# Two-layer trunk: state-space mixer, differential attention and two gated FFNs

A Trainium2 kernel in raw Bass, and a series of changes to it. Each change is traced through the code, then its result is given.

Weights stream through two slots in numbered units that count on across all phases. SP loads a unit into `raw`, ScalarE copies its high half to `w_hi`, GpSimd subtracts to get the low half in `w_lo` (VectorE does this for some units), and TensorE forms three products per chunk. The semaphores `hi_made`, `lo_made` and `unit_done` hold running unit counts, so a wait names `ph.U0 + j` plus an offset, and `raw_in` counts 16 for each load of its slot. A `raw` slot is refilled only after the unit two before it is split, and a `w_hi` slot only after that unit's products. VectorE empties the accumulator banks in `MIX` and the FFN up phases (ScalarE does so in the out phases), runs the convolutions and recurrences, and orders its own dependent steps through `dve_done`, whose count `ch` and `ch.loop` track across `Fori` loops. ScalarE supplies activations, and SP broadcasts the scanned decays back from DRAM.

## The inputs

The reference program's inputs, by name, type and shape:

~~~text
x: float32 [1, 512, 1024]
ssm_w_in: float32 [1, 1024, 6176]
ssm_conv_w: float32 [1, 4, 4096]
ssm_conv_b: float32 [1, 4096]
ssm_dt_bias: float32 [1, 32]
ssm_A_log: float32 [1, 32]
ssm_D: float32 [1, 32]
ssm_norm_g: float32 [1, 2048]
ssm_w_out: float32 [1, 2048, 1024]
attn_w_qkv: float32 [1, 1024, 3072]
attn_lambda_q1: float32 [1, 64]
attn_lambda_k1: float32 [1, 64]
attn_lambda_q2: float32 [1, 64]
attn_lambda_k2: float32 [1, 64]
attn_subln_g: float32 [1, 128]
attn_w_out: float32 [1, 1024, 1024]
norm_mix_pre: float32 [2, 1024]
norm_mix_post: float32 [2, 1024]
norm_ffn_pre: float32 [2, 1024]
norm_ffn_post: float32 [2, 1024]
ffn_w_up: float32 [2, 1024, 5632]
ffn_conv_w: float32 [2, 3, 5632]
ffn_conv_b: float32 [2, 5632]
ffn_w_down: float32 [2, 2816, 1024]
~~~

## The kernel

This version passes the check below. Parts that the changes do not touch are left out, as marked.

~~~python
import math
from contextlib import ExitStack, contextmanager
import numpy as np
import concourse.bass as bass
from concourse import mybir
F32 = mybir.dt.float32
F32R = mybir.dt.float32r
ALU = mybir.AluOpType
ACT = mybir.ActivationFunctionType
AX = mybir.AxisListType
P = 128
S = 512
NB = S // P
D = 1024
KC = D // P
DI = 2 * D
YC = DI // P
NG, HG, HD = 8, 4, 64
HS = NG * HG
SSM_T, FFN_T = 4, 3
NH, DH = 8, 64
DFF = 2816
FC = DFF // P
HU = FC // 2
UW = HU * P
EPS = 1e-6
LAMBDA_INIT = 0.8 - 0.6 * math.exp(-0.3 * 1)
MASKED = -1e30
NORM0 = 0
SSM0 = NORM0 + 8 * KC
SSMW = 4 * (SSM_T + 1) + 4
FFN0 = SSM0 + NG * SSMW
FFNW = 2 * (FFN_T + 1)
SUBLN = FFN0 + 2 * FC * FFNW
DTB = SUBLN + 1
ALOG = DTB + 1
NPAR = ALOG + 1
# ... lines 38 to 57 left out
    def __init__(self, sem):
        self.sem, self.n, self.dyn = sem, 0, 0
# ... lines 60 to 62 left out
    def value(self):
        return self.n + self.dyn
    @contextmanager
    def loop(self, i, start, trips, per):
        first = self.n
        self.dyn = (i - start) * per
        yield
        assert self.n - first == per, (self.n - first, per)
        self.dyn = 0
        self.n = first + per * trips
def trunk(nc, x_in, w_mix, w_sout, w_up0, w_dn0, w_qkv, w_aout, w_up1, w_dn1, params, lam_in, out):
    ctx = ExitStack()
    with ctx:
        MIX, SOUT, UP0, DN0, QKV, AOUT, UP1, DN1 = PH = phases()
        dram_of = dict(zip(PH, (w_mix, w_sout, w_up0, w_dn0, w_qkv, w_aout, w_up1, w_dn1)))
        def sb(name, shape, dt=F32, scope=ctx):
            return scope.enter_context(nc.sbuf_tensor(name, shape, dt))
        def sem(name):
            return ctx.enter_context(nc.semaphore(name))
# ... lines 82 to 109 left out
        with ExitStack() as ssm:
# ... lines 111 to 141 left out
            zs = sb("zs", [P, 2, S], scope=ssm)
            tri = sb("tri", [P, P], scope=ssm)
            dt_tok = sb("dt_tok", [P, NB, HS], scope=ssm)
            nacs = sb("nacs", [P, NB, HS], scope=ssm)
            acs_tok = sb("acs_tok", [P, NB, HS], scope=ssm)
            wdec = sb("wdec", [P, NB, HS], scope=ssm)
            nac_g = sb("nac_g", [P, NB, HG], scope=ssm)
        with ExitStack() as ffn:
            h_hi = sb("h_hi", [P, FC, S], F32R, scope=ffn)
            h_lo = sb("h_lo", [P, FC, S], F32R, scope=ffn)
            ug_f = sb("ug_f", [P, FFN_T - 1 + S], scope=ffn)
            cg = sb("cg", [P, S], scope=ffn)
            cu = sb("cu", [P, S], scope=ffn)
# ... lines 155 to 175 left out
        bank = [ctx.enter_context(nc.psum_tensor(f"bank{i}", [P, S], F32)) for i in range(2)]
        b_norm = ctx.enter_context(nc.psum_tensor("b_norm", [P, S], F32))
        b_x = ctx.enter_context(nc.psum_tensor("b_x", [P, 2, S], F32))
        b_cb = ctx.enter_context(nc.psum_tensor("b_cb", [P, S], F32))
        b_y = ctx.enter_context(nc.psum_tensor("b_y", [P, 2, S], F32))
        scores_in = (b_x, b_y)
        b_tr, b_pv = b_cb, b_norm
        scratch = nc.dram_tensor("scratch", [2, HS, S], F32).ap()
# ... lines 184 to 201 left out
            sem("dt_in"), sem("dt_exp"), sem("al_exp"), sem("acs_ready"), sem("ecs_ready"))
        dtr_ready, tok_ready, tot_ready, dec_in, dec_exp = (
            sem("dtr_ready"), sem("tok_ready"), sem("tot_ready"), sem("dec_in"), sem("dec_exp"))
        silu_ready = sem("silu_ready")
        trb_ready, trx_ready, cb_ready, st_ready, y_ready = (
            sem("trb_ready"), sem("trx_ready"), sem("cb_ready"), sem("st_ready"), sem("y_ready"))
        btok_ready, skip_ready, seg_ready, seg_exp = (
            sem("btok_ready"), sem("skip_ready"), sem("seg_ready"), sem("seg_exp"))
        xw_ready, cbm_ready, prev_ready, m_ready, cs_ready = (
            sem("xw_ready"), sem("cbm_ready"), sem("prev_ready"), sem("m_ready"), sem("cs_ready"))
        y_gated, ysq_ready, ysq_added, y_normed = (
            sem("y_gated"), sem("ysq_ready"), sem("ysq_added"), sem("y_normed"))
        yhi_ready, ylo_ready = sem("yhi_ready"), sem("ylo_ready")
        table_in = sem("table_in")
# ... lines 216 to 219 left out
            sem("a_ready"), sem("tr_ready"), sem("tr_copied"))
        pv_ready, ob_ready, on_ready, ohi_ready, olo_ready = (
            sem("pv_ready"), sem("ob_ready"), sem("on_ready"), sem("ohi_ready"), sem("olo_ready"))
        lam_dots, lam_exps, dist_made = sem("lam_dots"), sem("lam_exps"), sem("dist_made")
        ch = Chain(dve_done)
        N_CONST = 19
        MIX_CHAIN = 4 * (SSM_T - 1) + 11
        ATT_CHAIN = 2 * (4 * 3 + 4)
        order = ["pre0", "group"] + ["post1", "pre1", "post2", "pre2", "head"] + ["post3", "pre3", "post4"]
        norm_no, n = {}, 0
        for name in order:
            norm_no[name] = n
            n += {"group": NG, "head": NH}.get(name, 1)
# ... lines 233 to 236 left out
        def col(c):
            return par[:, bass.ds(c, 1)]
        def slot_of(ph, j):
            return (ph.U0 + j) % 2
        def acc_of(ph, j):
            return bank[(ph.Q0 + j) % 2]
        def load_unit(sp, ph, j, rep):
            slot = slot_of(ph, rep)
            if not (isinstance(j, int) and ph.U0 + j < 2):
                sp.wait_ge(lo_made, ph.U0 + j - 1)
            sp.dma_start(raw[:, slot, 0:ph.width], dram_of[ph][j]).then_inc(raw_in[slot], 16)
        def split_hi(act, ph, j, rep):
            slot, U = slot_of(ph, rep), ph.U0 + j
            act.wait_ge(raw_in[slot], 8 * U + (16 - 8 * slot))
            if not (isinstance(j, int) and U < 2):
                act.wait_ge(unit_done, U - 1)
            nc.scalar.activation(w_hi[:, slot, 0:ph.width], raw[:, slot, 0:ph.width],
                                 ACT.Copy).then_inc(hi_made, 1)
        def split_lo(pool, ph, j, rep):
            slot = slot_of(ph, rep)
            pool.wait_ge(hi_made, ph.U0 + j + 1)
            nc.gpsimd.tensor_tensor(w_lo[:, slot, 0:ph.width], raw[:, slot, 0:ph.width],
                                    w_hi[:, slot, 0:ph.width].bitcast(F32), ALU.subtract).then_inc(lo_made, 1)
        def split_lo_dve(dve, ph, j):
            slot = slot_of(ph, j)
            dve.wait_ge(hi_made, ph.U0 + j + 1)
            nc.vector.tensor_tensor(w_lo[:, slot, 0:ph.width], raw[:, slot, 0:ph.width],
                                    w_hi[:, slot, 0:ph.width].bitcast(F32), ALU.subtract).then_inc(lo_made, 1)
        def ahead(split, eng, ph, j, rep=None):
            if isinstance(j, int) and j >= ph.units:
                k = PH.index(ph) + 1
                if k < len(PH):
                    split(eng, PH[k], j - ph.units, j - ph.units)
            else:
                split(eng, ph, j, j if rep is None else rep)
        def wait_bank(pe, ph, j):
            if isinstance(j, int) and j < 2:
                if ph.prev is not None:
                    pv = ph.prev
                    pe.wait_ge(evac[pv.kind], pv.before[pv.kind] + pv.chunks - 1 + j)
            else:
                pe.wait_ge(evac[ph.kind], ph.before[ph.kind] + j - 1)
        def product(acc, slot, c, hi, lo, first, last):
            wh, wl = w_hi[:, slot, c * P:(c + 1) * P], w_lo[:, slot, c * P:(c + 1) * P]
            nc.tensor.matmul(acc[:], wh, hi, start=first, stop=False)
            nc.tensor.matmul(acc[:], wh, lo, start=False, stop=False)
            return nc.tensor.matmul(acc[:], wl, hi, start=False, stop=last)
        def in_unit(pe, ph, j, rep):
            pe.wait_ge(lo_made, ph.U0 + j + 1)
            wait_bank(pe, ph, j)
            for c in range(KC):
# ... lines 288 to 327 left out
        def norm_before(n):
            return norm_no[[k for k in sum_no if sum_no[k] == n - 1][0]]
# ... lines 330 to 338 left out
        def add_square(pool, name, m, rep):
            n = sum_no[name]
            if isinstance(m, int) and m == KC - 1:
                return
            if isinstance(m, int) and m == 0:
                if n:
                    pool.wait_ge(stat_ready, norm_before(n) + 1)
            else:
                pool.wait_ge(sq_added, (KC - 1) * n + m)
            pool.wait_ge(sq_ready, KC * n + m + 1)
            if isinstance(m, int) and m == 0:
                nc.gpsimd.tensor_copy(ssq[:], sq[:, 0, :]).then_inc(sq_added, 1)
            else:
                nc.gpsimd.tensor_tensor(ssq[:], ssq[:], sq[:, rep % 2, :], ALU.add).then_inc(sq_added, 1)
# ... lines 353 to 363 left out
        GAINS = {0: (None, (0, 0)), 1: ((0, 1), (0, 2)), 2: ((0, 3), (1, 0)), 3: ((1, 1), (1, 2)), 4: ((1, 3), None)}
        POOL_ADDS = {b: (1, 3, 5) for b in range(1, 4)}
# ... lines 366 to 371 left out
        def wait_x_scaled(eng, b):
            wait_x(eng, b, KC - 1)
# ... lines 374 to 412 left out
        def boundary_pool(pool, b, nxt=None):
            def add(m):
                pool.wait_ge(scaled, sum(len(POOL_ADDS[k]) for k in range(1, b)) + POOL_ADDS[b].index(m) + 1)
                nc.gpsimd.tensor_tensor(x[:, m, :], x[:, m, :], mbuf[:, m, :], ALU.add).then_inc(x_new_pool, 1)
            for m in range(KC):
                if b and m in POOL_ADDS[b]:
                    add(m)
                if nxt is not None and m:
                    add_square(pool, f"pre{b}", m - 1, m - 1)
            if nxt is not None:
                pool.wait_ge(lo_made, nxt.U0 + 3)
# ... lines 424 to 473 left out
        def out_chunk_act(act, ph, m, rep, b, units_before):
# ... lines 475 to 477 left out
            nc.scalar.activation(mbuf[:, m, :], acc[:], ACT.Copy).then_inc(evac["out"], 1)
        def out_halves(eng, ph, i, split, chunk, last=False):
            ahead(split, eng, ph, 4 * i + 2, 2)
            ahead(split, eng, ph, 4 * i + 3, 3)
# ... lines 482 to 486 left out
            if not last:
                chunk(2 * i + 1, 1, 4 * i + 4)
        def out_wholes(eng, ph, i, split, chunk, last=False):
            ahead(split, eng, ph, 2 * i + 2, 2)
            chunk(2 * i, 0, 2 * i + 1)
# ... lines 492 to 496 left out
        def out_phase(eng, ph, body, split, chunk):
            n = KC // 2
            body(eng, ph, 0, split, chunk)
            with eng.Fori(1, n - 1) as i:
                body(eng, ph, i, split, chunk)
            body(eng, ph, n - 1, split, chunk, True)
# ... lines 503 to 507 left out
            act.wait_ge(table_in, b)
            out_phase(act, ph, body, split, lambda m, rep, u: out_chunk_act(act, ph, m, rep, b, u))
            boundary_act(act, b, nxt)
        def out_phase_pool(pool, ph, body, b, nxt=None):
            out_phase(pool, ph, body, split_lo, lambda m, rep, u: add_square(pool, f"post{b}", m, rep))
            boundary_pool(pool, b, nxt)
        def conv(dve, ph, j, rep, ug, taps, wcol, dst, n_conv):
            dve.wait_ge(unit_done, ph.U0 + j + 1)
            if not (isinstance(n_conv, int) and n_conv == 0):
                dve.wait_ge(conv_ready, n_conv)
            nc.vector.tensor_tensor(ug[:, taps - 1:taps - 1 + S], acc_of(ph, rep)[:], r_pre[:],
                                    ALU.mult).then_inc(evac["in"], 1)
            dve.wait_ge(evac["in"], ph.before["in"] + j + 1)
            ch(nc.vector.tensor_scalar(dst, ug[:, taps - 1:taps - 1 + S], col(wcol + taps - 1), col(wcol + taps),
                                       ALU.mult, ALU.add))
            for t in range(taps - 1):
                dve.wait_ge(dve_done, ch.value())
                ins = nc.vector.scalar_tensor_tensor(dst, ug[:, t:t + S], col(wcol + t), dst, ALU.mult, ALU.add)
                if t < taps - 2:
                    ch(ins)
            ins.then_inc(conv_ready, 1)
        def mix_y_pe(pe, g):
            pe.wait_ge(m_ready, g)
            pe.wait_ge(cs_ready, g)
            pe.wait_ge(prev_ready, g)
            for jj in range(2):
                for c in range(NB):
                    for half in range(2):
# ... lines 536 to 539 left out
                        if c:
                            last = nc.tensor.matmul(dst, prev[:, c - 1, hh, :],
                                                    cs_t[:, hh, (c - 1) * P:c * P], start=False, stop=True)
            last.then_inc(y_ready, 1)
        def mix_pe(pe, g, skip_x0=False, before=True):
            if not skip_x0:
                in_unit(pe, MIX, 1 + 6 * g, 1)
# ... lines 547 to 556 left out
            if before:
                pe.wait_ge(ysq_added, g)
                pe.wait_ge(btok_ready, g)
                norm_stat(yt[:, 0, :], 1)
            if skip_x0:
# ... lines 562 to 573 left out
            if skip_x0:
                pe.wait_ge(tok_ready, 1)
                nc.tensor.matmul(b_cb[:, 0:NB * HS], last_row[:], acs_tok[:].rearrange("p c h -> p (c h)"),
                                 start=True, stop=True).then_inc(tot_ready, 1)
            if before:
                norm_bcast(pe, norm_no["group"] + g - 1, split=True)
# ... lines 580 to 603 left out
            pe.wait_ge(xw_ready, g + 1)
            pe.wait_ge(btok_ready, g + 1)
            for c in range(NB - 1):
                last = nc.tensor.matmul(b_x[:, c // 2, (c % 2) * 2 * P:(c % 2) * 2 * P + 2 * P], btok[:, c, :],
                                        xdd[:, c, :, :].rearrange("p h d -> p (h d)"), start=True, stop=True)
            last.then_inc(st_ready, 1)
        def mix_act(act, g, first=False, proj=True, before=True, mid=None):
            def silu(dst, src):
                nc.scalar.activation(dst, src, ACT.Silu).then_inc(silu_ready, 1)
            if proj:
                ahead(split_hi, act, MIX, 3 + 6 * g, 3)
                act.wait_ge(conv_ready, 4 * g + 1)
                if before:
                    act.wait_ge(trx_ready, g)
                silu(xc[:, 0, :], cv_s[:])
                if first:
                    act.wait_ge(dt_in, 1)
                    nc.scalar.activation(t_e[:], t_w[:], ACT.Exp).then_inc(dt_exp, 1)
                    nc.scalar.activation(d_ea[:], par[0:HS, ALOG:ALOG + 1], ACT.Exp).then_inc(al_exp, 1)
                ahead(split_hi, act, MIX, 4 + 6 * g, 4)
            if before:
# ... lines 625 to 627 left out
            if proj:
                act.wait_ge(conv_ready, 4 * g + 2)
                silu(xc[:, 1, :], cv_s[:])
                if first:
                    act.wait_ge(acs_ready, 1)
                    nc.scalar.activation(d_z[:], d_acs[:], ACT.Exp).then_inc(ecs_ready, 1)
            if proj:
                ahead(split_hi, act, MIX, 5 + 6 * g, 5)
            if mid is not None:
                mid(0)
            if before:
                norm_root(act, norm_no["group"] + g - 1)
            if mid is not None:
                mid(1)
            if not proj:
                return
            act.wait_ge(conv_ready, 4 * g + 3)
            if before:
                act.wait_ge(cb_ready, g)
            silu(bT[:], cv_s[:])
            ahead(split_hi, act, MIX, 6 + 6 * g, 6)
            act.wait_ge(conv_ready, 4 * g + 4)
            if before:
# ... lines 651 to 653 left out
            for jj in range(2):
                nc.scalar.activation(yt[:, jj, :], xc[:, jj, :], ACT.Copy,
                                     scale=col(SSM0 + SSMW * g + 4 * (SSM_T + 1) + jj)).then_inc(skip_ready, 1)
            ahead(split_hi, act, MIX, 7 + 6 * g, 7)
            act.wait_ge(evac["in"], 6 * g + 6)
            silu(zs[:, 0, :], zs[:, 0, :])
            if first:
                act.wait_ge(dec_in, 1)
                nc.scalar.activation(wdec[:], wdec[:], ACT.Exp).then_inc(dec_exp, 1)
            act.wait_ge(trb_ready, g + 1)
            if before:
                act.wait_ge(st_ready, g)
            nc.scalar.activation(btok[:].rearrange("p c n -> p (c n)"), b_norm[:], ACT.Copy).then_inc(btok_ready, 1)
            act.wait_ge(seg_ready, g + 1)
            nc.scalar.activation(m_t[:], m_t[:], ACT.Exp).then_inc(seg_exp, 1)
            ahead(split_hi, act, MIX, 8 + 6 * g, 8)
            act.wait_ge(evac["in"], 6 * g + 7)
            silu(zs[:, 1, :], zs[:, 1, :])
        def add_y_squares(pool, g):
            pool.wait_ge(ysq_ready, 2 * g)
            nc.gpsimd.tensor_tensor(yt[:, 0, :], yt[:, 0, :], yt[:, 1, :], ALU.add).then_inc(ysq_added, 1)
        def mix_pool(pool, g, first=False):
            for c in range(6):
                ahead(split_lo, pool, MIX, 3 + c + 6 * g, 3 + c)
                if c == 0 and not first:
                    add_y_squares(pool, g)
                if c == 4:
                    pool.wait_ge(silu_ready, 6 * g + 4)
                    pool.wait_ge(ecs_in, 16 * g + 16)
                    if not first:
                        pool.wait_ge(y_ready, g)
                    nc.gpsimd.tensor_tensor(cs_t[:], cT[:, P:S].unsqueeze(1).to_broadcast([P, HG, S - P]),
                                            ecs_bc[:, :, P:S], ALU.mult).then_inc(cs_ready, 1)
        def y_at(k):
            return ybuf[:, k, :]
        def mix_conv(dve, g, c, first):
            if not (first and c == 0):
                dve.wait_ge(silu_ready, 6 * g + c if c else 6 * g - 2)
            conv(dve, MIX, 1 + 6 * g + c, 1 + c, ug_s, SSM_T, SSM0 + SSMW * g + (SSM_T + 1) * c, cv_s[:], 4 * g + c)
        def y_gate_dve(dve, g):
            dve.wait_ge(y_ready, g)
            dve.wait_ge(skip_ready, 2 * g)
            dve.wait_ge(silu_ready, 6 * g)
            for jj in range(2):
                ch(nc.vector.tensor_tensor(yt[:, jj, :], b_y[:, jj, :], yt[:, jj, :], ALU.add))
            for jj in range(2):
                dve.wait_ge(dve_done, ch.value() - 1 + jj)
                nc.vector.tensor_tensor(y_at(2 * g - 2 + jj), yt[:, jj, :], zs[:, jj, :], ALU.mult).then_inc(y_gated, 1)
        def y_norm_dve(dve, g):
            dve.wait_ge(bc_ready, norm_no["group"] + g)
            dve.wait_ge(y_gated, 2 * g)
            dve.wait_ge(ysq_ready, 2 * g)
            for jj in range(2):
                nc.vector.scalar_tensor_tensor(
                    y_at(2 * g - 2 + jj), y_at(2 * g - 2 + jj),
                    col(SSM0 + SSMW * (g - 1) + 4 * (SSM_T + 1) + 2 + jj), b_norm[:],
                    ALU.mult, ALU.mult).then_inc(y_normed, 1)
        def dt_dve(dve):
            def step(ins):
                ch(ins)
                dve.wait_ge(dve_done, ch.value())
            dve.wait_ge(dtv_back, 1)
            step(nc.vector.tensor_copy(t_v[:], b_cb[:, 0:NB * HS]))
            nc.vector.scalar_tensor_tensor(t_w[:], t_v[:], -1.0, t_v[:], ALU.mult, ALU.min).then_inc(dt_in, 1)
            dve.wait_ge(dt_exp, 1)
            step(nc.vector.tensor_scalar(t_p[:], t_e[:], 2.0, None, ALU.add))
            step(nc.vector.reciprocal(t_p[:], t_p[:]))
            step(nc.vector.tensor_tensor(t_z[:], t_e[:], t_p[:], ALU.mult))
            step(nc.vector.tensor_tensor(t_w[:], t_z[:], t_z[:], ALU.mult))
            step(nc.vector.tensor_scalar(t_p[:], t_w[:], 1.0 / 15, None, ALU.mult))
            for k in (13, 11, 9, 7, 5, 3):
                step(nc.vector.scalar_tensor_tensor(t_p[:], t_p[:], 1.0 / k, t_w[:], ALU.add, ALU.mult))
            step(nc.vector.scalar_tensor_tensor(t_p[:], t_p[:], 1.0, t_z[:], ALU.add, ALU.mult))
            step(nc.vector.tensor_scalar(t_v[:], t_v[:], 0.0, None, ALU.max))
            nc.vector.scalar_tensor_tensor(dt_tok[:].rearrange("p c h -> p (c h)"), t_p[:], 2.0, t_v[:],
                                           ALU.mult, ALU.add).then_inc(dt_ready, 1)
        def acs_dve(dve):
            dve.wait_ge(al_exp, 1)
            dve.wait_ge(dt_back, 1)
            ch(nc.vector.tensor_scalar(d_e[:], b_cb[0:HS, :], d_ea[:], -1.0, ALU.mult, ALU.mult))
            dve.wait_ge(dve_done, ch.value())
            for c in range(NB):
                ins = nc.vector.tensor_tensor_scan(d_acs[:, c * P:(c + 1) * P], ones[0:HS, :],
                                                   d_e[:, c * P:(c + 1) * P], 0.0, ALU.mult, ALU.add)
            ins.then_inc(acs_ready, 1)
        def mix_dve(dve, g, first=False, proj=True, before=True, mid=None):
            if proj:
                mix_conv(dve, g, 0, first)
                if first:
                    dt_dve(dve)
            if before:
                y_gate_dve(dve, g)
            if proj:
                mix_conv(dve, g, 1, first)
# ... lines 748 to 759 left out
                                               -1.0, None, ALU.mult))
                    nc.vector.tensor_copy(acs_tok[:].rearrange("p c h -> p (c h)"),
                                          b_cb[:, 0:NB * HS]).then_inc(tok_ready, 1)
            if proj:
                dve.wait_ge(unit_done, 6 * g + 6)
                nc.vector.tensor_tensor(zs[:, 0, :], acc_of(MIX, 5)[:], r_pre[:], ALU.mult).then_inc(evac["in"], 1)
                if first:
                    dve.wait_ge(tot_ready, 1)
                    dve.wait_ge(dve_done, ch.value())
                    nc.vector.tensor_tensor(wdec[:].rearrange("p c h -> p (c h)"), b_cb[:, 0:NB * HS],
                                            nacs[:].rearrange("p c h -> p (c h)"), ALU.add).then_inc(dec_in, 1)
            if before:
                y_norm_dve(dve, g)
            if not proj:
                return
            if not first:
                dve.wait_ge(seg_ready, g)
            ch(nc.vector.tensor_copy(nac_g[:], nacs[:, :, bass.ds(HG * g, HG)]))
            dve.wait_ge(dve_done, ch.value())
            dve.wait_ge(acs_in, 16 * g + 16)
            if not first:
                dve.wait_ge(y_ready, g)
            for hh in range(HG):
                for c in range(NB):
                    ins = nc.vector.tensor_scalar(m_t[:, hh, c * P:(c + 1) * P], acs_bc[:, hh, c * P:(c + 1) * P],
                                                  nac_g[:, c, hh:hh + 1], 0.0, ALU.add, ALU.min)
            ins.then_inc(seg_ready, 1)
            if first:
                dve.wait_ge(dec_exp, 1)
                ch(nc.vector.tensor_tensor(wdec[:], wdec[:], dt_tok[:], ALU.mult))
                dve.wait_ge(dve_done, ch.value())
            dve.wait_ge(trx_ready, g + 1)
            if not first:
                dve.wait_ge(st_ready, g)
            for wgt, dst in ((dt_tok, xdt), (wdec, xdd)):
                for half in range(2):
                    ins = nc.vector.tensor_tensor(
# ... lines 797 to 799 left out
                        ALU.mult)
            ins.then_inc(xw_ready, 1)
            dve.wait_ge(cb_ready, g + 1)
            if not first:
                dve.wait_ge(m_ready, g)
            nc.vector.tensor_tensor(cbm[:].rearrange("p (c l) -> p c l", c=NB),
                                    b_cb[:].rearrange("p (c l) -> p c l", c=NB),
                                    tri[:].unsqueeze(1).to_broadcast([P, NB, P]), ALU.mult).then_inc(cbm_ready, 1)
            dve.wait_ge(unit_done, 6 * g + 7)
            nc.vector.tensor_tensor(zs[:, 1, :], acc_of(MIX, 6)[:], r_pre[:], ALU.mult).then_inc(evac["in"], 1)
            dve.wait_ge(st_ready, g + 1)
            dve.wait_ge(ecs_in, 16 * g + 16)
            if not first:
                dve.wait_ge(prev_ready, g)
            def st(c):
                return b_x[:, c // 2, (c % 2) * 2 * P:(c % 2) * 2 * P + 2 * P].rearrange("p (h d) -> p h d", h=HG)
            ch(nc.vector.tensor_copy(prev[:, 0, :, :], st(0)))
            for c in range(1, NB - 1):
                dve.wait_ge(dve_done, ch.value())
                ch(nc.vector.tensor_tensor(
                    pdec[:], prev[:, c - 1, :, :],
                    ecs_bc[:, :, (c + 1) * P - 1:(c + 1) * P].to_broadcast([P, HG, HD]), ALU.mult))
                dve.wait_ge(dve_done, ch.value())
                ins = nc.vector.tensor_tensor(prev[:, c, :, :], pdec[:], st(c), ALU.add)
                if c < NB - 2:
                    ch(ins)
            ins.then_inc(prev_ready, 1)
            dve.wait_ge(seg_exp, g + 1)
            dve.wait_ge(cbm_ready, g + 1)
            nc.vector.tensor_tensor(m_t[:], m_t[:], cbm[:].unsqueeze(1).to_broadcast([P, HG, S]),
                                    ALU.mult).then_inc(m_ready, 1)
        def y_split_act(act, ks):
            for k in ks:
                nc.scalar.activation(y_hi[:, k, :], y_at(k), ACT.Copy).then_inc(yhi_ready, 1)
        def y_split_dve(dve, ks):
            for k in ks:
                dve.wait_ge(yhi_ready, k + 1)
                nc.vector.tensor_tensor(y_lo[:, k, :], y_at(k), y_hi[:, k, :].bitcast(F32),
                                        ALU.subtract).then_inc(ylo_ready, 1)
        def ffn_pe(pe, up, dn, layer):
            with pe.Fori(1, FC) as m:
                in_unit(pe, up, 2 * m, 0)
                in_unit(pe, up, 2 * m + 1, 1)
            out_halves_pe(pe, dn, 0, h_hi, h_lo, HU, ready=lambda k: pe.wait_ge(hlo_ready, layer * FC + k + 1))
            with pe.Fori(1, KC // 2) as i:
                out_halves_pe(pe, dn, i, h_hi, h_lo, HU)
        def ffn_act(act, up, layer):
            def hidden_hi(m):
                act.wait_ge(hb_ready, layer * FC + m + 1)
                nc.scalar.activation(h_hi[:, m, :], hb[:], ACT.Copy).then_inc(hhi_ready, 1)
            def pair(m, first=False):
                if not first:
                    ahead(split_hi, act, up, 2 * m + 2, 2)
                    hidden_hi(m - 1)
                act.wait_ge(conv_ready, 4 * NG + layer * 2 * FC + 2 * m + 1)
                if not (first and layer == 0):
                    act.wait_ge(hb_ready, layer * FC + m)
                nc.scalar.activation(sg[:], cg[:], ACT.Silu).then_inc(gate_ready, 1)
                ahead(split_hi, act, up, 2 * m + 3, 3)
            pair(0, True)
            with act.Fori(1, FC - 1) as m:
                pair(m)
            pair(FC - 1)
            hidden_hi(FC - 1)
        def ffn_pool(pool, up):
            ahead(split_lo, pool, up, 3)
            with pool.Fori(1, FC - 1) as m:
                ahead(split_lo, pool, up, 2 * m + 2, 2)
                ahead(split_lo, pool, up, 2 * m + 3, 3)
            ahead(split_lo, pool, up, up.units)
            ahead(split_lo, pool, up, up.units + 1)
        def ffn_dve(dve, up, layer):
            base = layer * FC
            def hidden_lo(m):
                dve.wait_ge(hhi_ready, base + m + 1)
                nc.vector.tensor_tensor(h_lo[:, m, :], hb[:], h_hi[:, m, :].bitcast(F32),
                                        ALU.subtract).then_inc(hlo_ready, 1)
            def pair(m, first=False):
                n_conv = 4 * NG + 2 * base + 2 * m
                w = FFN0 + FFNW * base + FFNW * m
                if not (first and layer == 0):
                    dve.wait_ge(gate_ready, base + m)
                conv(dve, up, 2 * m, 0, ug_f, FFN_T, w, cg[:], n_conv)
                if not first:
                    hidden_lo(m - 1)
                if not (first and layer == 0):
                    dve.wait_ge(hb_ready, base + m)
                conv(dve, up, 2 * m + 1, 1, ug_f, FFN_T, w + FFN_T + 1, cu[:], n_conv + 1)
                dve.wait_ge(conv_ready, n_conv + 2)
                dve.wait_ge(gate_ready, base + m + 1)
                if not (first and layer == 0):
                    dve.wait_ge(hlo_ready, base + m)
                nc.vector.tensor_tensor(hb[:], sg[:], cu[:], ALU.mult).then_inc(hb_ready, 1)
            memzero = nc.vector.memset(ug_f[:, 0:FFN_T - 1], 0.0)
            ch(memzero)
            dve.wait_ge(dve_done, ch.value())
            pair(0, True)
            with dve.Fori(1, FC) as m, ch.loop(m, 1, FC - 1, 2 * (FFN_T - 1)):
                pair(m)
            hidden_lo(FC - 1)
        def use(h, name):
            if isinstance(h, int) and h == 1:
                return {"v": 0, "t0": 1, "t1": 2}[name]
            return 5 * h + (3 - 10) + {"t2": 0, "t3": 1, "v": 2, "t0": 3, "t1": 4}[name]
        def aout_start(pe, c):
            if c == 0:
                for j in range(2):
                    pe.wait_ge(lo_made, AOUT.U0 + j + 1)
                    wait_bank(pe, AOUT, j)
            pe.wait_ge(olo_ready, c + 1)
# ... lines 910 to 1117 left out
        def att_rounds(eng, part, chained=None):
            part(eng, 0, 0)
            part(eng, 1, 1)
            with eng.Fori(1, NH // 2) as i:
                if chained is None:
                    part(eng, 2 * i, 0)
                    part(eng, 2 * i + 1, 1)
                else:
                    with ch.loop(i, 1, NH // 2 - 1, chained):
                        part(eng, 2 * i, 0)
                        part(eng, 2 * i + 1, 1)
            part(eng, NH, 0)
            part(eng, NH + 1, 1)
        block = ctx.enter_context(nc.Block())
        @block.sync
        def _(sp):
            load_unit(sp, MIX, 0, 0)
            sp.dma_start(par[:], params).then_inc(par_in, 16)
            load_unit(sp, MIX, 1, 1)
            for m in range(KC):
                sp.dma_start(x[:, m, :], x_in[:, m, :]).then_inc(x_in_s[m], 16)
            sp.dma_start(lam_v[:], lam_in.partition_broadcast(P)).then_inc(lam_in_s, 16)
            def group(g, first=False):
                for c in range(6):
                    if c == 4:
                        if first:
                            load_unit(sp, MIX, 1 + c, 1 + c)
                            sp.wait_ge(acs_ready, 1)
                            sp.dma_start(scratch[0], d_acs[:]).then_inc(acs_out, 16)
                            sp.wait_ge(ecs_ready, 1)
                            sp.dma_start(scratch[1], d_z[:]).then_inc(ecs_out, 16)
                            sp.wait_ge(acs_out, 16)
                            sp.wait_ge(ecs_out, 16)
                        else:
                            sp.wait_ge(seg_ready, g)
                            sp.wait_ge(prev_ready, g)
                            sp.wait_ge(cs_ready, g)
                        for k, (dst, done) in enumerate(((acs_bc, acs_in), (ecs_bc, ecs_in))):
                            rows = scratch[k, bass.ds(HG * g, HG), :]
                            sp.dma_start(dst[:], rows.partition_broadcast(P)).then_inc(done, 16)
                    if not (first and c in (0, 4)):
                        load_unit(sp, MIX, 1 + 6 * g + c, 1 + c)
            group(0, True)
            with sp.Fori(1, NG) as g:
                group(g)
            for ph in PH[1:]:
                with sp.Fori(0, ph.units // 2) as i:
                    load_unit(sp, ph, 2 * i, 0)
                    load_unit(sp, ph, 2 * i + 1, 1)
            for m in range(KC):
                wait_x(sp, 4, m)
                sp.dma_start(out[:, m, :], x[:, m, :]).then_inc(y_sent, 16)
            sp.wait_ge(y_sent, 16 * KC)
        @block.gpsimd
        def _(pool):
            n = 0
            def const(ins):
                nonlocal n
                ins.then_inc(consts, 1)
                n += 1
            def picked(tile, base, step, cmp, fill, width=P):
                pool.wait_ge(consts, n)
                const(nc.gpsimd.affine_select(out=tile, in_=tile, compare_op=cmp, fill=fill, base=base,
                                              pattern=[[step, width]], channel_multiplier=1))
            const(nc.gpsimd.memset(ident[:], 0.0))
            picked(ident[:], 0, -1, ALU.not_equal, 1.0)
            const(nc.gpsimd.memset(ones[:], 1.0))
            const(nc.gpsimd.memset(eps[:], EPS))
            for i, width in enumerate((D, DI // NG, 2 * DH)):
                const(nc.gpsimd.memset(mean_col[:, i:i + 1], 1.0 / width))
            for h in range(NH):
                const(nc.gpsimd.memset(slopes[:, h:h + 1], 2.0 ** (-8.0 * (h + 1) / NH)))
            const(nc.gpsimd.memset(tri[:], 0.0))
            picked(tri[:], 0, -1, ALU.is_gt, 1.0)
            const(nc.gpsimd.memset(last_row[:], 0.0))
            picked(last_row[:], -(P - 1), 0, ALU.not_equal, 1.0)
            assert n == N_CONST, n
            boundary_pool(pool, 0, MIX)
            mix_pool(pool, 0, first=True)
            with pool.Fori(1, NG) as g:
                mix_pool(pool, g)
            add_y_squares(pool, NG)
            out_phase_pool(pool, SOUT, out_halves, 1, UP0)
            ffn_pool(pool, UP0)
            out_phase_pool(pool, DN0, out_halves, 2, QKV)
            def distances():
                nc.gpsimd.iota(dist_i[:], [[1, S]], base=P - S, channel_multiplier=-1).then_inc(dist_made, 1)
                pool.wait_ge(dist_made, 1)
                nc.gpsimd.tensor_copy(dist[:], dist_i[:]).then_inc(dist_made, 1)
                pool.wait_ge(dist_made, 2)
                nc.gpsimd.affine_select(out=dist[:], in_=dist[:], compare_op=ALU.is_ge, fill=MASKED, base=S - P,
                                        pattern=[[-1, S]], channel_multiplier=1).then_inc(dist_made, 1)
            def att_pool(eng, h, b):
                for j in range(3):
                    if not (isinstance(h, int) and (h >= NH or h + j == 0)):
                        ahead(split_lo, eng, QKV, 3 * h + 2 + j, 3 * b + 2 + j)
                        if isinstance(h, int) and h == 0 and j == 1:
                            distances()
            att_rounds(pool, att_pool)
            out_phase_pool(pool, AOUT, out_wholes, 3, UP1)
            ffn_pool(pool, UP1)
            out_phase_pool(pool, DN1, out_halves, 4)
        @block.scalar
        def _(act):
            act.wait_ge(consts, N_CONST)
            split_hi(act, MIX, 0, 0)
            split_hi(act, MIX, 1, 1)
            act.wait_ge(par_in, 16)
            boundary_act(act, 0, MIX)
            mix_act(act, 0, first=True, before=False)
            with act.Fori(1, NG) as g:
                mix_act(act, g)
            act.wait_ge(y_normed, 2 * NG - 2)
            act.wait_ge(seg_ready, NG)
            act.wait_ge(prev_ready, NG)
            act.wait_ge(cs_ready, NG)
            y_split_act(act, range(YC // 2))
            def mid(done):
                if not done:
                    y_split_act(act, range(YC // 2, YC - 2))
                ahead(split_hi, act, SOUT, 2 + done)
            mix_act(act, NG, proj=False, mid=mid)
            for k in range(YC - 2, YC):
                act.wait_ge(y_normed, k + 1)
                y_split_act(act, [k])
            out_phase_act(act, SOUT, out_halves, 1, UP0)
            ffn_act(act, UP0, 0)
            out_phase_act(act, DN0, out_halves, 2, QKV)
            att_rounds(act, att_act)
            out_phase_act(act, AOUT, out_wholes, 3, UP1)
            ffn_act(act, UP1, 1)
            out_phase_act(act, DN1, out_halves, 4)
        @block.vector
        def _(dve):
            dve.wait_ge(par_in, 16)
            dve.wait_ge(consts, N_CONST)
            ch(nc.vector.memset(ug_s[:, 0:SSM_T - 1], 0.0))
            ch(nc.vector.tensor_copy(ones_r[:], ones[:]))
            split_lo_dve(dve, MIX, 0)
            split_lo_dve(dve, MIX, 1)
            boundary_dve(dve, 0, MIX)
            dve.wait_ge(unit_done, 1)
            nc.vector.tensor_tensor(d_v[:], bank[0][0:HS, :], r_pre[0:HS, :], ALU.mult).then_inc(evac["in"], 1)
            dve.wait_ge(evac["in"], 1)
            nc.vector.tensor_scalar(d_v[:], d_v[:], par[0:HS, DTB:DTB + 1], None, ALU.add).then_inc(dtv_ready, 1)
            mix_dve(dve, 0, first=True, before=False)
            with dve.Fori(1, NG) as g, ch.loop(g, 1, NG - 1, MIX_CHAIN):
                mix_dve(dve, g)
            y_split_dve(dve, range(YC // 2))
            mix_dve(dve, NG, proj=False, mid=lambda: y_split_dve(dve, range(YC // 2, YC - 2)))
            y_split_dve(dve, range(YC - 2, YC))
            boundary_dve(dve, 1, UP0)
            ffn_dve(dve, UP0, 0)
            dve.wait_ge(lam_in_s, 16)
            ch(nc.vector.tensor_tensor(lam_p[:], lam_v[:, 0:2 * DH], lam_v[:, 2 * DH:4 * DH], ALU.mult))
            dve.wait_ge(dve_done, ch.value())
            nc.vector.tensor_reduce(lam_s[:, 0:2], lam_p[:].rearrange("p (a d) -> p a d", a=2), AX.X,
                                    ALU.add).then_inc(lam_dots, 1)
            ch(nc.vector.tensor_scalar(gsub[:], par[:, SUBLN:SUBLN + 1], 1.0 - LAMBDA_INIT, None, ALU.mult))
            boundary_dve(dve, 2, QKV)
            att_rounds(dve, att_dve, chained=ATT_CHAIN)
            boundary_dve(dve, 3, UP1)
            ffn_dve(dve, UP1, 1)
            boundary_dve(dve, 4)
        @block.tensor
        def _(pe):
            pe.wait_ge(consts, N_CONST)
            boundary_pe(pe, 0, MIX)
            mix_pe(pe, 0, skip_x0=True, before=False)
            with pe.Fori(1, NG) as g:
                mix_pe(pe, g)
            def mid(q):
                if q == 0:
                    pe.wait_ge(ysq_added, NG)
                    norm_stat(yt[:, 0, :], 1)
                elif q == 1:
                    norm_bcast(pe, norm_no["group"] + NG - 1, split=True)
            mix_y_pe(pe, NG)
            out_halves_pe(pe, SOUT, 0, y_hi, y_lo, KC, ready=lambda k: pe.wait_ge(ylo_ready, k + 1), mid=mid)
            with pe.Fori(1, KC // 2) as i:
                out_halves_pe(pe, SOUT, i, y_hi, y_lo, KC)
            boundary_pe(pe, 1, UP0)
            ffn_pe(pe, UP0, DN0, 0)
            boundary_pe(pe, 2, QKV)
            att_rounds(pe, att_pe)
            aout_start(pe, KC - 1)
            with pe.Fori(1, KC // 2) as i:
                for s in range(2):
                    pe.wait_ge(lo_made, AOUT.U0 + 2 * i + s + 1)
                    wait_bank(pe, AOUT, 2 * i + s)
                    for c in range(KC):
                        last = product(acc_of(AOUT, s), slot_of(AOUT, s), c, o_hi[:, c, :], o_lo[:, c, :],
                                       c == 0, c == KC - 1)
                    last.then_inc(unit_done, 1)
            boundary_pe(pe, 3, UP1)
            ffn_pe(pe, UP1, DN1, 1)
            boundary_pe(pe, 4)
# ... lines 1315 to 1321 left out
def _by_chunk(v):
    return v.reshape(-1, P).T
# ... lines 1324 to 1351 left out
def kernel(**inputs):
# ... lines 1353 to 1380 left out
    args = [nc.dram_tensor(k, v.shape, F32, kind="ExternalInput").ap() for k, v in arrays.items()]
    out = nc.dram_tensor("out", (P, KC, S), F32, kind="ExternalOutput").ap()
# ... lines 1383 to 1386 left out
~~~

## The check

Each version is built for the chip and then run in the instruction-level simulator with its race detector on. The run must end, and the outputs must be finite and agree with the reference within bounds. A version can fail by a data race (a PSUM bank conflict among them), a semaphore race, a deadlock, NaN or inf, wrong values, a read of memory that it has not written, or a refusal by the build. The simulator fills memory that was never written with NaN and refuses most reads of bytes that still belong to an earlier tile.

## Change 1, to the kernel above

~~~diff
--- before.py
+++ after.py
@@ -861,13 +861,8 @@
                 pair(m)
             pair(FC - 1)
             hidden_hi(FC - 1)
-        def ffn_pool(pool, up):
-            ahead(split_lo, pool, up, 3)
-            with pool.Fori(1, FC - 1) as m:
-                ahead(split_lo, pool, up, 2 * m + 2, 2)
-                ahead(split_lo, pool, up, 2 * m + 3, 3)
-            ahead(split_lo, pool, up, up.units)
-            ahead(split_lo, pool, up, up.units + 1)
+        def ffn_pool(pool, dn):
+            pool.wait_ge(lo_made, dn.U0 + 2)
         def ffn_dve(dve, up, layer):
             base = layer * FC
             def hidden_lo(m):
~~~

This change replaces the low-half splits in `ffn_pool` with a single wait on `lo_made`, computed from a parameter renamed `dn`, and leaves the call sites as they are. Two things are to be checked: whether every `UP0` and `UP1` unit still has its `w_lo` half written by some engine, and whether the `lo_made` count awaited for the argument passed is the one `out_phase_pool` needs.

The old body issued one `split_lo` for unit 3, two in each of the 20 rounds of `pool.Fori(1, FC - 1)`, and two for `up.units` and `up.units + 1`. These are 43 `lo_made` increments, for up units 3 to 43 and the first two down units. The diff deletes them and adds none on another engine, so after units 0 to 2 the count rests at UP0.U0 + 3.

The call is still `ffn_pool(pool, UP0)`, so `dn.U0 + 2` is UP0.U0 + 2. `boundary_pool` has already awaited `nxt.U0 + 3`, so the wait passes at once, although the `DN0` phase starts at its unit 2 and needs DN0.U0 + 2. GpSimd goes straight to that unit and waits `hi_made` for DN0.U0 + 3.

ScalarE, splitting in unit order, waits for the load of up unit 5. SP's `load_unit` for it waits `lo_made` for UP0.U0 + 4, and GpSimd's parked split holds the next increment. TensorE in `in_unit` for unit 3 wants the same count. The circle GpSimd, ScalarE, SP is closed and the run deadlocks.

Verdict: it deadlocks.

Result: the version deadlocked.

~~~text
DeadlockException: Deadlock detected!
simulate(): machine quiescent with 8 timeline(s) still parked — deadlock:
  Core 0: PL waits for ACT, ACT waits for SP, SP waits for PL.
  The program has branches, so an instruction said to be still to come may never run.
  Core 0: PL is stuck at I-569 (TensorTensor, kernel.py:258): hi_made (Sem117) is 70 and must be >= 112. ACT I-1300 (Activation, kernel.py:253) adds 1 on each pass of its loop, and ACT is stuck in that loop at I-1323; 49 more instructions would add to it.
  Core 0: ACT is stuck at I-1323 (EventSemaphore, just before kernel.py:253): raw_in0 (Sem110) is 560 and must be >= 576. SP I-205 (DMACopy, kernel.py:247) adds 16 on each pass of its loop, and SP is stuck in that loop at I-6173; 5 more instructions would add to it.
[cut]
~~~

## Change 2, to the kernel above

~~~diff
--- before.py
+++ after.py
@@ -257,8 +257,8 @@
             pool.wait_ge(hi_made, ph.U0 + j + 1)
             nc.gpsimd.tensor_tensor(w_lo[:, slot, 0:ph.width], raw[:, slot, 0:ph.width],
                                     w_hi[:, slot, 0:ph.width].bitcast(F32), ALU.subtract).then_inc(lo_made, 1)
-        def split_lo_dve(dve, ph, j):
-            slot = slot_of(ph, j)
+        def split_lo_dve(dve, ph, j, rep=None):
+            slot = slot_of(ph, j if rep is None else rep)
             dve.wait_ge(hi_made, ph.U0 + j + 1)
             nc.vector.tensor_tensor(w_lo[:, slot, 0:ph.width], raw[:, slot, 0:ph.width],
                                     w_hi[:, slot, 0:ph.width].bitcast(F32), ALU.subtract).then_inc(lo_made, 1)
@@ -511,7 +511,7 @@
         def out_phase_pool(pool, ph, body, b, nxt=None):
             out_phase(pool, ph, body, split_lo, lambda m, rep, u: add_square(pool, f"post{b}", m, rep))
             boundary_pool(pool, b, nxt)
-        def conv(dve, ph, j, rep, ug, taps, wcol, dst, n_conv):
+        def conv(dve, ph, j, rep, ug, taps, wcol, dst, n_conv, mid=None):
             dve.wait_ge(unit_done, ph.U0 + j + 1)
             if not (isinstance(n_conv, int) and n_conv == 0):
                 dve.wait_ge(conv_ready, n_conv)
@@ -520,6 +520,8 @@
             dve.wait_ge(evac["in"], ph.before["in"] + j + 1)
             ch(nc.vector.tensor_scalar(dst, ug[:, taps - 1:taps - 1 + S], col(wcol + taps - 1), col(wcol + taps),
                                        ALU.mult, ALU.add))
+            if mid is not None:
+                mid()
             for t in range(taps - 1):
                 dve.wait_ge(dve_done, ch.value())
                 ins = nc.vector.scalar_tensor_tensor(dst, ug[:, t:t + S], col(wcol + t), dst, ALU.mult, ALU.add)
@@ -861,13 +863,8 @@
                 pair(m)
             pair(FC - 1)
             hidden_hi(FC - 1)
-        def ffn_pool(pool, up):
-            ahead(split_lo, pool, up, 3)
-            with pool.Fori(1, FC - 1) as m:
-                ahead(split_lo, pool, up, 2 * m + 2, 2)
-                ahead(split_lo, pool, up, 2 * m + 3, 3)
-            ahead(split_lo, pool, up, up.units)
-            ahead(split_lo, pool, up, up.units + 1)
+        def ffn_pool(pool, dn):
+            pool.wait_ge(lo_made, dn.U0 + 2)
         def ffn_dve(dve, up, layer):
             base = layer * FC
             def hidden_lo(m):
@@ -879,12 +876,14 @@
                 w = FFN0 + FFNW * base + FFNW * m
                 if not (first and layer == 0):
                     dve.wait_ge(gate_ready, base + m)
-                conv(dve, up, 2 * m, 0, ug_f, FFN_T, w, cg[:], n_conv)
+                conv(dve, up, 2 * m, 0, ug_f, FFN_T, w, cg[:], n_conv,
+                     mid=None if first else lambda: ahead(split_lo_dve, dve, up, 2 * m + 2, 2))
                 if not first:
                     hidden_lo(m - 1)
                 if not (first and layer == 0):
                     dve.wait_ge(hb_ready, base + m)
-                conv(dve, up, 2 * m + 1, 1, ug_f, FFN_T, w + FFN_T + 1, cu[:], n_conv + 1)
+                conv(dve, up, 2 * m + 1, 1, ug_f, FFN_T, w + FFN_T + 1, cu[:], n_conv + 1,
+                     mid=lambda: ahead(split_lo_dve, dve, up, 2 * m + 3, 3))
                 dve.wait_ge(conv_ready, n_conv + 2)
                 dve.wait_ge(gate_ready, base + m + 1)
                 if not (first and layer == 0):
@@ -894,8 +893,9 @@
             ch(memzero)
             dve.wait_ge(dve_done, ch.value())
             pair(0, True)
-            with dve.Fori(1, FC) as m, ch.loop(m, 1, FC - 1, 2 * (FFN_T - 1)):
+            with dve.Fori(1, FC - 1) as m, ch.loop(m, 1, FC - 2, 2 * (FFN_T - 1)):
                 pair(m)
+            pair(FC - 1)
             hidden_lo(FC - 1)
         def use(h, name):
             if isinstance(h, int) and h == 1:
@@ -1198,7 +1198,7 @@
                 mix_pool(pool, g)
             add_y_squares(pool, NG)
             out_phase_pool(pool, SOUT, out_halves, 1, UP0)
-            ffn_pool(pool, UP0)
+            ffn_pool(pool, DN0)
             out_phase_pool(pool, DN0, out_halves, 2, QKV)
             def distances():
                 nc.gpsimd.iota(dist_i[:], [[1, S]], base=P - S, channel_multiplier=-1).then_inc(dist_made, 1)
@@ -1215,7 +1215,7 @@
                             distances()
             att_rounds(pool, att_pool)
             out_phase_pool(pool, AOUT, out_wholes, 3, UP1)
-            ffn_pool(pool, UP1)
+            ffn_pool(pool, DN1)
             out_phase_pool(pool, DN1, out_halves, 4)
         @block.scalar
         def _(act):
~~~

This change moves the low-half splits of the FFN up units from GpSimd into `conv` on VectorE, peels the last `pair`, and leaves `ffn_pool` a wait on `lo_made`. Two things are to be checked: whether each `hi_made` wait in `split_lo_dve` can be met without later VectorE work, and whether `lo_made` increments stay in unit order where GpSimd and VectorE hand over.

In `pair(m)` ScalarE splits unit 2m + 2 first and unit 2m + 3 last. `split_hi` for 2m + 2 wants `unit_done` at up.U0 + 2m + 1, which `conv` on unit 2m awaits before its `mid`; its load wants only unit 2m's low half. `split_hi` for 2m + 3 wants `unit_done` one higher, awaited by `conv` on unit 2m + 1. It also stands behind `hidden_hi(m - 1)` and the first `conv`'s `conv_ready`, both fed by VectorE work before the second `mid`. No `hi_made` wait needs later VectorE work.

After `boundary_pool` awaits `nxt.U0 + 3`, GpSimd makes no split until `ffn_pool` passes. VectorE's first `mid` split, unit 3, follows `conv`'s wait on unit 1's product, which itself awaited the counts of units 0 and 1; unit 2's half, which `boundary_pool` awaits but does not make, lies before it on VectorE.

`pair(FC - 1)` has an integer index, so `ahead` turns 44 and 45 into down units 0 and 1 at the down width. That brings `lo_made` to dn.U0 + 2, exactly what `ffn_pool(pool, DN0)` awaits before GpSimd splits down unit 2. The order holds.

Verdict: it passes the check.

Result: the version passed the check.

## Change 3, on top of change 2

~~~diff
--- before.py
+++ after.py
@@ -205,8 +205,8 @@
         silu_ready = sem("silu_ready")
         trb_ready, trx_ready, cb_ready, st_ready, y_ready = (
             sem("trb_ready"), sem("trx_ready"), sem("cb_ready"), sem("st_ready"), sem("y_ready"))
-        btok_ready, skip_ready, seg_ready, seg_exp = (
-            sem("btok_ready"), sem("skip_ready"), sem("seg_ready"), sem("seg_exp"))
+        btok_ready, skip_ready, nac_ready, seg_exp = (
+            sem("btok_ready"), sem("skip_ready"), sem("nac_ready"), sem("seg_exp"))
         xw_ready, cbm_ready, prev_ready, m_ready, cs_ready = (
             sem("xw_ready"), sem("cbm_ready"), sem("prev_ready"), sem("m_ready"), sem("cs_ready"))
         y_gated, ysq_ready, ysq_added, y_normed = (
@@ -223,7 +223,7 @@
         lam_dots, lam_exps, dist_made = sem("lam_dots"), sem("lam_exps"), sem("dist_made")
         ch = Chain(dve_done)
         N_CONST = 19
-        MIX_CHAIN = 4 * (SSM_T - 1) + 11
+        MIX_CHAIN = 4 * (SSM_T - 1) + 10
         ATT_CHAIN = 2 * (4 * 3 + 4)
         order = ["pre0", "group"] + ["post1", "pre1", "post2", "pre2", "head"] + ["post3", "pre3", "post4"]
         norm_no, n = {}, 0
@@ -666,8 +666,15 @@
             if before:
                 act.wait_ge(st_ready, g)
             nc.scalar.activation(btok[:].rearrange("p c n -> p (c n)"), b_norm[:], ACT.Copy).then_inc(btok_ready, 1)
-            act.wait_ge(seg_ready, g + 1)
-            nc.scalar.activation(m_t[:], m_t[:], ACT.Exp).then_inc(seg_exp, 1)
+            act.wait_ge(nac_ready, g + 1)
+            act.wait_ge(acs_in, 16 * g + 16)
+            if before:
+                act.wait_ge(y_ready, g)
+            for hh in range(HG):
+                for c in range(NB):
+                    ins = nc.scalar.activation(m_t[:, hh, c * P:(c + 1) * P], acs_bc[:, hh, c * P:(c + 1) * P],
+                                               ACT.Exp, bias=nac_g[:, c, hh:hh + 1])
+            ins.then_inc(seg_exp, 1)
             ahead(split_hi, act, MIX, 8 + 6 * g, 8)
             act.wait_ge(evac["in"], 6 * g + 7)
             silu(zs[:, 1, :], zs[:, 1, :])
@@ -676,7 +683,6 @@
             nc.gpsimd.tensor_tensor(yt[:, 0, :], yt[:, 0, :], yt[:, 1, :], ALU.add).then_inc(ysq_added, 1)
         def mix_pool(pool, g, first=False):
             for c in range(6):
-                ahead(split_lo, pool, MIX, 3 + c + 6 * g, 3 + c)
                 if c == 0 and not first:
                     add_y_squares(pool, g)
                 if c == 4:
@@ -691,7 +697,8 @@
         def mix_conv(dve, g, c, first):
             if not (first and c == 0):
                 dve.wait_ge(silu_ready, 6 * g + c if c else 6 * g - 2)
-            conv(dve, MIX, 1 + 6 * g + c, 1 + c, ug_s, SSM_T, SSM0 + SSMW * g + (SSM_T + 1) * c, cv_s[:], 4 * g + c)
+            conv(dve, MIX, 1 + 6 * g + c, 1 + c, ug_s, SSM_T, SSM0 + SSMW * g + (SSM_T + 1) * c, cv_s[:], 4 * g + c,
+                 mid=lambda: ahead(split_lo_dve, dve, MIX, 3 + 6 * g + c, 3 + c))
         def y_gate_dve(dve, g):
             dve.wait_ge(y_ready, g)
             dve.wait_ge(skip_ready, 2 * g)
@@ -765,6 +772,7 @@
             if proj:
                 dve.wait_ge(unit_done, 6 * g + 6)
                 nc.vector.tensor_tensor(zs[:, 0, :], acc_of(MIX, 5)[:], r_pre[:], ALU.mult).then_inc(evac["in"], 1)
+                ahead(split_lo_dve, dve, MIX, 7 + 6 * g, 7)
                 if first:
                     dve.wait_ge(tot_ready, 1)
                     dve.wait_ge(dve_done, ch.value())
@@ -775,17 +783,8 @@
             if not proj:
                 return
             if not first:
-                dve.wait_ge(seg_ready, g)
-            ch(nc.vector.tensor_copy(nac_g[:], nacs[:, :, bass.ds(HG * g, HG)]))
-            dve.wait_ge(dve_done, ch.value())
-            dve.wait_ge(acs_in, 16 * g + 16)
-            if not first:
-                dve.wait_ge(y_ready, g)
-            for hh in range(HG):
-                for c in range(NB):
-                    ins = nc.vector.tensor_scalar(m_t[:, hh, c * P:(c + 1) * P], acs_bc[:, hh, c * P:(c + 1) * P],
-                                                  nac_g[:, c, hh:hh + 1], 0.0, ALU.add, ALU.min)
-            ins.then_inc(seg_ready, 1)
+                dve.wait_ge(seg_exp, g)
+            nc.vector.tensor_copy(nac_g[:], nacs[:, :, bass.ds(HG * g, HG)]).then_inc(nac_ready, 1)
             if first:
                 dve.wait_ge(dec_exp, 1)
                 ch(nc.vector.tensor_tensor(wdec[:], wdec[:], dt_tok[:], ALU.mult))
@@ -828,8 +827,9 @@
             ins.then_inc(prev_ready, 1)
             dve.wait_ge(seg_exp, g + 1)
             dve.wait_ge(cbm_ready, g + 1)
-            nc.vector.tensor_tensor(m_t[:], m_t[:], cbm[:].unsqueeze(1).to_broadcast([P, HG, S]),
-                                    ALU.mult).then_inc(m_ready, 1)
+            nc.vector.scalar_tensor_tensor(m_t[:], m_t[:], 1.0, cbm[:].unsqueeze(1).to_broadcast([P, HG, S]),
+                                           ALU.min, ALU.mult).then_inc(m_ready, 1)
+            ahead(split_lo_dve, dve, MIX, 8 + 6 * g, 8)
         def y_split_act(act, ks):
             for k in ks:
                 nc.scalar.activation(y_hi[:, k, :], y_at(k), ACT.Copy).then_inc(yhi_ready, 1)
@@ -1149,7 +1149,7 @@
                             sp.wait_ge(acs_out, 16)
                             sp.wait_ge(ecs_out, 16)
                         else:
-                            sp.wait_ge(seg_ready, g)
+                            sp.wait_ge(seg_exp, g)
                             sp.wait_ge(prev_ready, g)
                             sp.wait_ge(cs_ready, g)
                         for k, (dst, done) in enumerate(((acs_bc, acs_in), (ecs_bc, ecs_in))):
@@ -1197,6 +1197,7 @@
             with pool.Fori(1, NG) as g:
                 mix_pool(pool, g)
             add_y_squares(pool, NG)
+            pool.wait_ge(lo_made, SOUT.U0 + 2)
             out_phase_pool(pool, SOUT, out_halves, 1, UP0)
             ffn_pool(pool, DN0)
             out_phase_pool(pool, DN0, out_halves, 2, QKV)
@@ -1228,7 +1229,7 @@
             with act.Fori(1, NG) as g:
                 mix_act(act, g)
             act.wait_ge(y_normed, 2 * NG - 2)
-            act.wait_ge(seg_ready, NG)
+            act.wait_ge(seg_exp, NG)
             act.wait_ge(prev_ready, NG)
             act.wait_ge(cs_ready, NG)
             y_split_act(act, range(YC // 2))
~~~

This change moves the `MIX` low-half splits to VectorE and forms `m_t` on ScalarE by `ACT.Exp` with bias `nac_g`, clamping to 1.0 afterwards in the `cbm` multiply. Two things are to be checked: whether `m_t` comes out right where `acs_bc` plus `nac_g` is positive, and whether the `hi_made` waits now in `mix_dve` form no cycle with ScalarE's waits.

`acs_dve` sums dt times exp of `ALOG` times -1.0 along each 128-column block, so the sums fall with the column. With `nac_g` the negated sum at row p, the argument at column l is the sum at l minus the sum at p. For l < p it is positive, up to 127 steps of decay. The version it starts from applied `ALU.add, ALU.min` against 0.0 before `ACT.Exp`; now `ACT.Exp` takes the raw sum. dt is a softplus, ln 2 at input 0, so even exp of `ALOG` equal to 1 gives 88.0 over 127 steps, and fp32 exp overflows near 88.7. No printed line bounds it, and a slightly larger dt or `ALOG` overflows, so ScalarE writes inf into `m_t`.

The `mid` split of unit 3 + 6g + c stands after `conv` awaited `unit_done` 2 + 6g + c, the count `split_hi` needs, and ScalarE's own `conv_ready` wait there is at most 4g + c. The splits of units 7 + 6g and 8 + 6g likewise follow VectorE's waits for `unit_done` 6g + 6 and 6g + 7. No cycle forms.

The check refuses inf. A chip would not be harmed: `ALU.min` brings the value to 1.0, and `cbm` is zero there because `tri` is.

Verdict: it produces NaN or inf.

Result: the version produced NaN or inf.

~~~text
NonfiniteError: dt.float32@acs_bc_set+1024:[[2048, 128], [1, 128]]_acted has 10 nonfinite elements, 0.06103515625%
~~~

## Change 4, on top of change 2

~~~diff
--- before.py
+++ after.py
@@ -145,7 +145,7 @@
             nacs = sb("nacs", [P, NB, HS], scope=ssm)
             acs_tok = sb("acs_tok", [P, NB, HS], scope=ssm)
             wdec = sb("wdec", [P, NB, HS], scope=ssm)
-            nac_g = sb("nac_g", [P, NB, HG], scope=ssm)
+            acs_g = sb("acs_g", [P, NB, HG], scope=ssm)
         with ExitStack() as ffn:
             h_hi = sb("h_hi", [P, FC, S], F32R, scope=ffn)
             h_lo = sb("h_lo", [P, FC, S], F32R, scope=ffn)
@@ -205,8 +205,8 @@
         silu_ready = sem("silu_ready")
         trb_ready, trx_ready, cb_ready, st_ready, y_ready = (
             sem("trb_ready"), sem("trx_ready"), sem("cb_ready"), sem("st_ready"), sem("y_ready"))
-        btok_ready, skip_ready, seg_ready, seg_exp = (
-            sem("btok_ready"), sem("skip_ready"), sem("seg_ready"), sem("seg_exp"))
+        btok_ready, skip_ready, col_ready, seg_ready, seg_exp = (
+            sem("btok_ready"), sem("skip_ready"), sem("col_ready"), sem("seg_ready"), sem("seg_exp"))
         xw_ready, cbm_ready, prev_ready, m_ready, cs_ready = (
             sem("xw_ready"), sem("cbm_ready"), sem("prev_ready"), sem("m_ready"), sem("cs_ready"))
         y_gated, ysq_ready, ysq_added, y_normed = (
@@ -223,7 +223,7 @@
         lam_dots, lam_exps, dist_made = sem("lam_dots"), sem("lam_exps"), sem("dist_made")
         ch = Chain(dve_done)
         N_CONST = 19
-        MIX_CHAIN = 4 * (SSM_T - 1) + 11
+        MIX_CHAIN = 4 * (SSM_T - 1) + 10
         ATT_CHAIN = 2 * (4 * 3 + 4)
         order = ["pre0", "group"] + ["post1", "pre1", "post2", "pre2", "head"] + ["post3", "pre3", "post4"]
         norm_no, n = {}, 0
@@ -609,6 +609,16 @@
                 last = nc.tensor.matmul(b_x[:, c // 2, (c % 2) * 2 * P:(c % 2) * 2 * P + 2 * P], btok[:, c, :],
                                         xdd[:, c, :, :].rearrange("p h d -> p (h d)"), start=True, stop=True)
             last.then_inc(st_ready, 1)
+        def segments(act, g, first=False):
+            act.wait_ge(col_ready, g + 1)
+            act.wait_ge(acs_in, 16 * g + 16)
+            if not first:
+                act.wait_ge(y_ready, g)
+            for hh in range(HG):
+                for c in range(NB):
+                    ins = nc.scalar.activation(m_t[:, hh, c * P:(c + 1) * P], acs_bc[:, hh, c * P:(c + 1) * P],
+                                               ACT.Relu, bias=acs_g[:, c, hh:hh + 1], scale=-1.0)
+            ins.then_inc(seg_ready, 1)
         def mix_act(act, g, first=False, proj=True, before=True, mid=None):
             def silu(dst, src):
                 nc.scalar.activation(dst, src, ACT.Silu).then_inc(silu_ready, 1)
@@ -643,6 +653,8 @@
                 mid(1)
             if not proj:
                 return
+            if not first:
+                segments(act, g)
             act.wait_ge(conv_ready, 4 * g + 3)
             if before:
                 act.wait_ge(cb_ready, g)
@@ -666,8 +678,10 @@
             if before:
                 act.wait_ge(st_ready, g)
             nc.scalar.activation(btok[:].rearrange("p c n -> p (c n)"), b_norm[:], ACT.Copy).then_inc(btok_ready, 1)
+            if first:
+                segments(act, g, True)
             act.wait_ge(seg_ready, g + 1)
-            nc.scalar.activation(m_t[:], m_t[:], ACT.Exp).then_inc(seg_exp, 1)
+            nc.scalar.activation(m_t[:], m_t[:], ACT.Exp, scale=-1.0).then_inc(seg_exp, 1)
             ahead(split_hi, act, MIX, 8 + 6 * g, 8)
             act.wait_ge(evac["in"], 6 * g + 7)
             silu(zs[:, 1, :], zs[:, 1, :])
@@ -740,6 +754,9 @@
             ins.then_inc(acs_ready, 1)
         def mix_dve(dve, g, first=False, proj=True, before=True, mid=None):
             if proj:
+                if not first:
+                    dve.wait_ge(seg_ready, g)
+                    nc.vector.tensor_copy(acs_g[:], acs_tok[:, :, bass.ds(HG * g, HG)]).then_inc(col_ready, 1)
                 mix_conv(dve, g, 0, first)
                 if first:
                     dt_dve(dve)
@@ -765,6 +782,7 @@
             if proj:
                 dve.wait_ge(unit_done, 6 * g + 6)
                 nc.vector.tensor_tensor(zs[:, 0, :], acc_of(MIX, 5)[:], r_pre[:], ALU.mult).then_inc(evac["in"], 1)
+                ahead(split_lo_dve, dve, MIX, 7 + 6 * g, 7)
                 if first:
                     dve.wait_ge(tot_ready, 1)
                     dve.wait_ge(dve_done, ch.value())
@@ -774,18 +792,8 @@
                 y_norm_dve(dve, g)
             if not proj:
                 return
-            if not first:
-                dve.wait_ge(seg_ready, g)
-            ch(nc.vector.tensor_copy(nac_g[:], nacs[:, :, bass.ds(HG * g, HG)]))
-            dve.wait_ge(dve_done, ch.value())
-            dve.wait_ge(acs_in, 16 * g + 16)
-            if not first:
-                dve.wait_ge(y_ready, g)
-            for hh in range(HG):
-                for c in range(NB):
-                    ins = nc.vector.tensor_scalar(m_t[:, hh, c * P:(c + 1) * P], acs_bc[:, hh, c * P:(c + 1) * P],
-                                                  nac_g[:, c, hh:hh + 1], 0.0, ALU.add, ALU.min)
-            ins.then_inc(seg_ready, 1)
+            if first:
+                nc.vector.tensor_copy(acs_g[:], acs_tok[:, :, 0:HG]).then_inc(col_ready, 1)
             if first:
                 dve.wait_ge(dec_exp, 1)
                 ch(nc.vector.tensor_tensor(wdec[:], wdec[:], dt_tok[:], ALU.mult))
@@ -830,6 +838,7 @@
             dve.wait_ge(cbm_ready, g + 1)
             nc.vector.tensor_tensor(m_t[:], m_t[:], cbm[:].unsqueeze(1).to_broadcast([P, HG, S]),
                                     ALU.mult).then_inc(m_ready, 1)
+            ahead(split_lo_dve, dve, MIX, 8 + 6 * g, 8)
         def y_split_act(act, ks):
             for k in ks:
                 nc.scalar.activation(y_hi[:, k, :], y_at(k), ACT.Copy).then_inc(yhi_ready, 1)
@@ -1197,6 +1206,7 @@
             with pool.Fori(1, NG) as g:
                 mix_pool(pool, g)
             add_y_squares(pool, NG)
+            pool.wait_ge(lo_made, SOUT.U0 + 2)
             out_phase_pool(pool, SOUT, out_halves, 1, UP0)
             ffn_pool(pool, DN0)
             out_phase_pool(pool, DN0, out_halves, 2, QKV)
~~~

This change builds `m_t` on ScalarE in `segments`, with `ACT.Relu` and a negated `ACT.Exp`, from `acs_g`, and adds two `MIX` low-half splits to `mix_dve`. Two things are to be checked: whether each `MIX` unit is split into `w_lo` and counted in `lo_made` exactly once, and whether `acs_g`, `acs_bc` and `m_t` are ready where `segments` now runs.

`mix_pool` keeps `ahead(split_lo, pool, MIX, 3 + c + 6 * g, 3 + c)` for c from 0 to 5, units 3 to 8 of each group. `mix_dve` now also splits `7 + 6 * g` and `8 + 6 * g`, so both are written twice and add 4 to `lo_made` instead of 2.

SP's load of unit 8 waits `lo_made` for 7, meaning unit 6 is split and slot 0 of `raw` is free. GpSimd's split of unit 6 gives that 7. VectorE's split of unit 7 stands behind its wait for `unit_done` 6 and awaits `hi_made` 8. ScalarE's half for unit 7 needs `unit_done` 6 and a load that awaited count 6. Nothing places GpSimd's unit 6 before VectorE's increment, so either can satisfy SP, and SP may overwrite `raw` while GpSimd still reads unit 6.

`segments` awaits `col_ready` for `acs_g`, `acs_in` for `acs_bc` and `y_ready` before reusing `m_t`; SP refills `acs_bc` only after `seg_ready`. Those hold. The doubled splits leave a semaphore race on `lo_made`.

Verdict: it fails with a semaphore race.

Result: the version failed with a semaphore race.

~~~text
SemaphoreRace: DVE (I-2264) increments semaphore 118:lo_made from 7 to 8 and is not ordered after SP (I-6256)'s wait for it >= 7, which can be met by Pool (I-418) (incremented it to 7) and also by this update: on hardware the wait may pass after either.
~~~
